# A change to a kernel

A Trainium2 kernel in Tile. Each change is traced through the code before it is run; then its result is given, and at the end why.

## The inputs

From the reference program:

~~~python
D_MODEL = 1024
BATCH = 1
SEQ = 1024
DEPTH = 2
DEC_BATCH = 1
DEC_SEQ = 64
PAST_LEN = 1024
CHUNK = 64
N_EVEN = (DEPTH + 1) // 2
N_ODD = DEPTH // 2
D_POOL = D_MODEL // 2
POOL_WINDOWS = (2, 4, 8, 16)
N_POOL_GROUPS = len(POOL_WINDOWS)
POOL_GROUP = D_POOL // N_POOL_GROUPS
POOL_STATE = max(POOL_WINDOWS) - 1
D_RNN = D_MODEL // 2
N_RNN_BLOCKS = 8
RNN_BLOCK = D_RNN // N_RNN_BLOCKS
CONV_WIDTH = 4
RG_C = 8.0
HEAD_DIM = 64
N_Q_HEADS = D_MODEL // HEAD_DIM
N_KV_HEADS = 4
GROUP = N_Q_HEADS // N_KV_HEADS
WINDOW = 128
N_MEM = 256
N_MEM_HEADS = 4
MEM_HEAD_DIM = D_MODEL // N_MEM_HEADS
D_FF = 4 * D_MODEL
EPS = 1e-6
NEG_INF = -1e30
kernel_name = 'hybrid_stream_pool_rglru_swa_step'
~~~

The reference program's inputs, by name, type and shape:

~~~text
x_prompt: float32 [1, 1024, 1024]
x_sample: float32 [1, 64, 1024]
state_pool: float32 [1, 1, 15, 512]
state_conv: float32 [1, 1, 3, 512]
state_lru: float32 [1, 1, 512]
cache_swa_k: float32 [1, 1, 128, 4, 64]
cache_swa_v: float32 [1, 1, 128, 4, 64]
cache_mem_k: float32 [2, 1, 256, 4, 256]
cache_mem_v: float32 [2, 1, 256, 4, 256]
mem_prompt: float32 [1, 256, 1024]
norm_mix: float32 [2, 1024]
norm_cross: float32 [2, 1024]
norm_mem: float32 [2, 1024]
norm_mlp: float32 [2, 1024]
norm_final: float32 [1024]
w_in_even: float32 [1, 1024, 1536]
conv_w: float32 [1, 4, 512]
conv_b: float32 [1, 512]
w_rg_a: float32 [1, 8, 64, 64]
b_rg_a: float32 [1, 512]
w_rg_x: float32 [1, 8, 64, 64]
b_rg_x: float32 [1, 512]
rg_lambda: float32 [1, 512]
pool_w: float32 [1, 4, 128, 128]
pool_scale: float32 [1, 512]
w_out_even: float32 [1, 1024, 1024]
w_qkv_odd: float32 [1, 1024, 1536]
attn_sinks: float32 [1, 16]
w_o_odd: float32 [1, 1024, 1024]
w_mq: float32 [2, 1024, 1024]
w_mk: float32 [2, 1024, 1024]
w_mv: float32 [2, 1024, 1024]
w_mo: float32 [2, 1024, 1024]
w_up: float32 [2, 1024, 4096]
w_down: float32 [2, 4096, 1024]
~~~

## The kernel

This version passes the check below. Parts that the changes do not touch are left out, as marked.

~~~python
from contextlib import ExitStack
import concourse.bass as bass
import concourse.tile as tile
from concourse import mybir
from concourse.masks import make_identity
F32 = mybir.dt.float32
F32R = mybir.dt.float32r
AF = mybir.ActivationFunctionType
OP = mybir.AluOpType
AX = mybir.AxisListType
D = 1024
KC = D // 128
NT1 = 512
NT2 = 576
T = NT1 + NT2
WIDTH = (NT1, NT2)
# ... lines 17 to 26 left out
U11, U21, U22, T1, T2, T3, T4, U12 = range(8)
S2, S3, S4, S1 = range(4)
SEVEN = [
    ((0, 0), U11, ((0, 0), (0, 1), (1, 0), (1, 1)), "add"),
    ((1, 1), T4, ((1, 0),), "subtract"),
    (S3, T3, ((1, 0), (1, 1)), "add"),
    (S1, T1, ((0, 1), (1, 1)), "add"),
    (S2, T2, ((0, 1), (1, 0), (1, 1)), "add"),
    (S4, U22, ((0, 1),), "add"),
    ((0, 1), U21, ((0, 0),), "add"),
]
TH = T // 2
def body(ctx, tc, I, O):
# ... lines 40 to 44 left out
    def f32(ap):
        return ap.bitcast(F32)
# ... lines 47 to 50 left out
    hpp = ctx.enter_context(tc.tile_pool(name="hpp", bufs=8))
    nrm = ctx.enter_context(tc.tile_pool(name="nrm", bufs=1))
    scr = ctx.enter_context(tc.tile_pool(name="scr", bufs=1, space=bass.MemoryType.DRAM))
# ... lines 54 to 64 left out
    def cols(w, c0, n, k0=0, nk=KC):
        ncols = w.shape[-1]
        return [(slice(0, 128), None, dram(w, k0 * 128 * ncols + c0, [[ncols, 128], [128 * ncols, nk], [1, n]]))]
    def q_cols(w, p, g):
        ncols = w.shape[-1]
        return [(slice(0, 128), h, dram(w, (8 * p + 4 * h + g) * 64, [[ncols, 128], [128 * ncols, KC], [1, 64]]))
                for h in range(2)]
    def o_rows(w, n):
        ncols = w.shape[-1]
        out = []
        for h in range(2):
            for p in range(2):
                src = dram(w, (8 * p + 4 * h) * 64 * ncols + n * 128, [[ncols, 64], [64 * ncols, 4], [1, 128]])
                out.append((slice(64 * h, 64 * h + 64), p, src))
        return out
    plan = []
    for l in range(2):
        for j in range(4):
            for c in range(2):
                plan.append((("mk", l, 2 * j + c), "n", cols(I["w_mk"][l], (2 * j + c) * 128, 128)))
            for i in range(2):
                plan.append((("mv", l, j, i), "d", cols(I["w_mv"][l], j * 256, 256, 4 * i, 4)))
    def plan_dense(w, order, tag):
        for n in order:
            plan.append(((tag, n), "n", cols(w, n * 128, 128)))
    IN_ORDER = [4, 8, 0, 5, 9, 1, 6, 10, 2, 7, 3, 11]
    def plan_cross(l):
        for s in range(2):
            plan_dense(I["w_mq"][l], range(8), ("mq", l, s))
            plan_dense(I["w_mo"][l], range(8), ("mo", l, s))
    def plan_mlp(l):
        stops.append(len(plan))
        w = I["w_down"][l]
        for m, (q, *_) in enumerate(SEVEN):
            for g in range(8):
                if isinstance(q, int):
                    src = sums[l][g][:, q]
                else:
                    src = dram(w, (4 * g + q[1]) * 128 * D + q[0] * 512, [[D, 128], [256 * D, 2], [1, 512]])
                plan.append((("down", l, m, g), "s", [(slice(0, 128), None, src)]))
    stops = []
    sums = [[scr.tile([128, 4, 2, 512], F32, name=f"sums{l}_{g}") for g in range(8)] for l in range(2)]
    plan_dense(I["w_in_even"][0], IN_ORDER, ("in", 0))
    plan_dense(I["w_in_even"][0], IN_ORDER[:3], ("in", 1))
    plan_dense(I["w_out_even"][0], range(8), ("out", 0))
    plan_dense(I["w_in_even"][0], IN_ORDER[3:], ("in", 1))
    plan_dense(I["w_out_even"][0], range(8), ("out", 1))
    plan_cross(0)
    plan_mlp(0)
    for s in range(2):
        plan_dense(I["w_qkv_odd"][0], (8, 9, 10, 11), ("kv", s))
        for pg in range(8):
            plan.append(((("q", s), pg), "q", q_cols(I["w_qkv_odd"][0], pg // 4, pg % 4)))
        for n in range(8):
            plan.append(((("wo", s), n), "o", o_rows(I["w_o_odd"][0], n)))
    plan_cross(1)
    plan_mlp(1)
    class Weights:
        def __init__(self):
            self.loaded, self.split, self.used = 0, 0, 0
# ... lines 125 to 127 left out
        def load(self):
            if self.loaded >= self.stop or self.staged >= self.room:
                return False
            key, kind, pieces = plan[self.loaded]
            self.staged += 1
            st = wst.tile([128, 1024], F32, tag="st", name="st")
            for rows, part, src in pieces:
                if kind == "n":
                    dst = st.rearrange("p (k n) -> p k n", n=128)
                elif kind == "d":
                    dst = st.rearrange("p (k n) -> p k n", n=256)
                elif kind == "s":
                    dst = st.rearrange("p (k n) -> p k n", n=512)
                elif kind == "q":
                    dst = st.rearrange("p (k h n) -> p k h n", h=2, n=64)[:, :, part]
                else:
                    dst = st.rearrange("p (q k n) -> p q k n", q=2, n=128)[rows, part]
                nc.sync.dma_start(dst, src)
            self.stage[self.loaded] = st
            self.loaded += 1
            return True
        def do_split(self):
            st = self.stage.pop(self.split)
            key, kind, pieces = plan[self.split]
# ... lines 152 to 155 left out
            act.activation(wt[:, 0], st, AF.Copy)
            dve.tensor_tensor(wt[:, 1], st, f32(wt[:, 0]), OP.subtract)
            self.tiles[self.split] = wt
            self.staged -= 1
            self.split += 1
        def ahead(self, n=2):
            while self.split < min(self.used + n, self.stop):
                while self.load():
                    pass
                if plan[self.split][1] == "s" and self.more is None:
                    return
                self.do_split()
            while self.load():
                pass
        def resume(self, l, room):
            self.stop, self.room = (stops + [len(plan)])[l + 1], room
        def get(self, key):
            assert plan[self.used][0] == key, (plan[self.used][0], key)
            if self.used not in self.tiles:
                self.ahead()
            wt = self.tiles.pop(self.used)
            self.used += 1
# ... lines 178 to 187 stand in the diff
            small, big = [], []
            for k in ks:
                h, l = rhs(k)
                wh, wl = wt[:, 0, k, c0:c0 + 128], wt[:, 1, k, c0:c0 + 128]
                small += [(wl, h), (wh, l)]
                big.append((wh, h))
            terms += small + big
        product(ps, terms, [])
    def split(h, l, src, on_act=True):
        if on_act:
            act.activation(h, src, AF.Copy)
        else:
            dve.tensor_copy(h, src)
        dve.tensor_tensor(l, src, f32(h), OP.subtract)
    class Pair:
        def __init__(self, whole=True):
            self.h, self.l = [], []
            if whole:
                self.more()
                self.more()
        def more(self):
            self.h.append(hpp.tile([128, 4, NT2], F32R, tag="hp", name="hpH"))
            self.l.append(hpp.tile([128, 4, NT2], F32R, tag="hp", name="hpL"))
        def at(self, c, c0=0, n=None, rows=slice(0, 128)):
            n = NT2 - c0 if n is None else n
            return (self.h[c // 4][rows, c % 4, c0:c0 + n], self.l[c // 4][rows, c % 4, c0:c0 + n])
        def rhs(self, c0, n):
            return lambda k: self.at(k, c0, n)
# ... lines 216 to 225 left out
    x = [[xpool.tile([128, WIDTH[s]], F32, name=f"x{s}_{c}") for c in range(KC)] for s in range(2)]
    class Norm:
        def __init__(self, s, g, pair=True, plain=False):
            self.s, self.g, self.plain = s, g, plain
            self.n = WIDTH[s]
            self.rc = self.rb = None
            self.count = 0
            self.pair = Pair() if pair and not plain else None
            self.out = None if pair else [hpp.tile([128, 4, NT2], F32, tag="hp", name="yT") for _ in range(2)]
            if pair or plain:
                self.ss = nrm.tile([128, NT2], F32, tag="ss", name="ss", bufs=1)
            else:
                self.ss = hpp.tile([128, 4, NT2], F32, tag="hp", name="ssT")[:, 0]
        def chunk(self, c):
            xc, n = x[self.s][c], self.n
            g = gcol[:, c, self.g:self.g + 1]
            if self.plain:
                pass
            elif self.pair is not None:
                h, l = self.pair.at(c, 0, n)
                act.activation(h, xc, AF.Copy, scale=g)
                dve.scalar_tensor_tensor(l, xc, g, f32(h), OP.mult, OP.subtract)
            else:
                act.activation(self.out[c // 4][:, c % 4, :n], xc, AF.Copy, scale=g)
            self.count += 1
            if self.count == 1:
                act.activation(self.ss[:, :n], xc, AF.Square)
            else:
                sq = nrm.tile([128, NT2], F32, tag="sq", name="sq", bufs=1)
                act.activation(sq[:, :n], xc, AF.Square)
                dve.tensor_tensor(self.ss[:, :n], self.ss[:, :n], sq[:, :n], OP.add)
        def columns(self, bank=t_bank):
# ... lines 258 to 265 left out
            self.rc = nrm.tile([128, 8], F32, tag="rc", name="rc", bufs=2)
            rc = self.rc
            for m, b0, b1 in ((128, 0, 4), (64, 4, nb)):
                if b1 > b0:
                    dve.tensor_scalar(rc[:m, b0:b1], ps[:m, b0:b1], 1.0 / D, EPS, op0=OP.mult, op1=OP.add)
                    pool.tensor_tensor(rc[:m, b0:b1], rc[:m, b0:b1], mhalf[:m, b0:b1], OP.pow)
        def rows(self, bank=t_bank):
            if self.rb is not None:
# ... lines 274 to 276 left out
            self.rb = nrm.tile([128, NT2], F32, tag="rb", name="rb", bufs=2)
# ... lines 278 to 280 left out
            act.activation(self.rb[:, :512], ps, AF.Copy)
            if n > 512:
                ps = bank()
                pe.transpose(ps[:, :64], self.rc[:64, 4:5].to_broadcast([64, 128]), ident[:64, :64])
                act.activation(self.rb[:, 512:n], ps[:, :64], AF.Copy)
    def load_vectors(p):
        v1 = p.tile([NCOL, D], F32, name="v1")
        for i, nm in ((G_MEM, "norm_mem"), (G_MIX, "norm_mix"), (G_CROSS, "norm_cross"), (G_MLP, "norm_mlp")):
            pool.dma_start(v1[i:i + 2], I[nm])
        pool.dma_start(v1[G_FIN:G_FIN + 1], I["norm_final"][None, :])
        v2 = p.tile([NV, 512], F32, name="v2")
        for i, ap in ((V_CONVW, I["conv_w"][0]), (V_CONVB, I["conv_b"]), (V_BA, I["b_rg_a"]), (V_BX, I["b_rg_x"]),
                      (V_LAM, I["rg_lambda"]), (V_PSC, I["pool_scale"]), (V_SCONV, I["state_conv"][0, 0]),
                      (V_SLRU, I["state_lru"][0]), (V_SPOOL, I["state_pool"][0, 0])):
            pool.dma_start(v2[i:i + ap.shape[0]], ap)
        raw = p.tile([128, 16], F32, name="sinks")
        pool.dma_start(raw, dram(I["attn_sinks"], 0, [[0, 128], [1, 16]]))
        for h in range(2):
            dve.tensor_copy(sink[64 * h:64 * h + 64, 0], raw[64 * h:64 * h + 64, h::2])
# ... lines 300 to 302 left out
        ps = t_bank()
# ... lines 304 to 306 left out
        ps = t_bank()
# ... lines 308 to 310 left out
    def load_x(s):
        xp = I["x_prompt"][0]
        xs = I["x_sample"][0]
        nat = []
        for b in range(4):
            if b % 2 == 0:
                t = hpp.tile([128, 4, NT2], F32, tag="hp", name="xn").rearrange("p a b -> p (a b)")
            nat.append(t[:, b % 2 * D:b % 2 * D + D])
            pool.dma_start(nat[b], xp[START[s] + 128 * b:START[s] + 128 * b + 128, :])
        if s:
            t = hpp.tile([128, 4, NT2], F32, tag="hp", name="xn").rearrange("p a b -> p (a b)")
            nat.append(t[:, :D])
            pool.dma_start(nat[4][:64], xs)
        yield
        for c in range(KC):
# ... lines 326 to 328 left out
            act.activation(x[s][c][:, :512], ps, AF.Copy)
# ... lines 330 to 333 left out
            yield
    kvd = {}
    def memory_load(p):
        mn = p.tile([128, 2, D], F32, name="memn")
        gm = p.tile([2, D], F32, name="memg")
        nc.sync.dma_start(gm, I["norm_mem"])
        nc.sync.dma_start(mn[:, 0], I["mem_prompt"][0, :128])
        W.load()
        nc.sync.dma_start(mn[:, 1], I["mem_prompt"][0, 128:])
        W.load()
        ps = t_bank()
# ... lines 345 to 349 left out
        for b in range(2):
            for c in range(KC):
                at = 256 * (c % 2) + 128 * b
                pe.transpose(banks[c // 2][:, at:at + 128], mn[:, b, c * 128:(c + 1) * 128], ident)
        return mn, banks, gT
    def factors(p, mn):
        ms = p.tile([128, 2], F32, name="mems")
        junk = hpp.tile([128, 4, NT2], F32, tag="hp", name="junk").rearrange("p a b -> p (a b)")[:, :D]
        for b in range(2):
            act.activation(junk, mn[:, b], AF.Square, accum_out=ms[:, b:b + 1])
        dve.tensor_scalar(ms, ms, 1.0 / D, EPS, op0=OP.mult, op1=OP.add)
        pool.tensor_tensor(ms, ms, mhalf[:, :2], OP.pow)
        rb = p.tile([128, 256], F32, name="memrb")
        ps = mm_bank()
        for b in range(2):
            pe.transpose(ps[:, 128 * b:128 * b + 128], ms[:, b:b + 1].to_broadcast([128, 128]), ident)
        act.activation(rb, ps[:, :256], AF.Copy)
        return ms, rb
    def memory_kv(p, mn, banks, gT):
        mT = p.tile([128, KC, 256], F32, name="memT")
        for l in range(2):
            mh = p.tile([128, KC, 256], F32R, tag="mh", name="mh", bufs=1)
            ml = p.tile([128, KC, 256], F32R, tag="ml", name="ml", bufs=1)
            for c in range(KC):
                g = gT[:, c, l:l + 1]
                src = mT[:, c] if l else banks[c // 2][:, 256 * (c % 2):256 * (c % 2) + 256]
                act.activation(mh[:, c], src, AF.Copy, scale=g)
                dve.scalar_tensor_tensor(ml[:, c], src, g, f32(mh[:, c]), OP.mult, OP.subtract)
                if l == 0 and c % 2:
                    dve.tensor_copy(mT[:, c - 1:c + 1].rearrange("p a b -> p (a b)"), banks[c // 2])
            if l == 0:
                ms, rb = factors(p, mn)
            for j in range(4):
                kT = p.tile([128, 2, 256], F32, tag="kT", name="kT", bufs=2)
                nat = p.tile([128, 2, 256], F32, tag="mnat", name="mnat", bufs=3)
                for c in range(2):
                    wt = W.get(("mk", l, 2 * j + c))
                    ps = mm_bank()
                    dense(ps[:, :256], wt, 0, KC, lambda k: (mh[:, k], ml[:, k]))
                    dve.tensor_tensor(kT[:, c], ps[:, :256], rb, OP.mult)
                    W.ahead()
# ... lines 391 to 395 left out
                act.activation(nat.rearrange("p a b -> p (a b)"), pt, AF.Copy)
                pool.dma_start(O["mem_k_p"][l, 0, :, j, :].rearrange("(m p) d -> p m d", p=128), nat)
                kvd[l, 0, j] = scr.tile([128, 2, 256], F32, name=f"kT{l}_{j}")
# ... lines 399 to 401 left out
                for i in range(2):
                    wt = W.get(("mv", l, j, i))
                    for b in range(2):
                        for k in range(4):
                            h, lo = (t[:, 4 * i + k, b * 128:b * 128 + 128] for t in (mh, ml))
                            terms = ((lo, wt[:, 0, k]), (h, wt[:, 1, k]), (h, wt[:, 0, k]))
# ... lines 408 to 416 left out
    class Mixer:
# ... lines 418 to 472 left out
        def scaled(self, dst, pad, s, b, ps, rb):
            b0, bn = b
            for o, n, q in self.pieces(s):
                lo, hi = max(o, b0), min(o + n, b0 + bn)
                if lo < hi:
                    at = lo + pad * (q + 1)
                    dve.tensor_tensor(dst[:, at:at + hi - lo], ps[:, lo - b0:hi - b0], rb[:, lo:hi], OP.mult)
# ... lines 480 to 485 left out
        def project(self, s, norm):
            rb = None
            for idx, n in enumerate(IN_ORDER):
# ... lines 489 to 494 left out
                if idx == 0:
                    norm.rows()
                    rb = norm.rb
# ... lines 498 to 525 left out
        def rnn_chunk(self, s, c, U, job):
# ... lines 527 to 583 left out
            while job.gate is None:
                yield "wait"
# ... lines 586 to 588 left out
            while not self.open[s]:
                yield "wait"
# ... lines 591 to 596 left out
        def pool_chunk(self, s, g, U):
# ... lines 598 to 609 left out
            for k in range(g + 1):
                nxt = p.tile([128, 606], F32, tag=f"A{k % 2}", name=f"A{k % 2}", bufs=1)
                st = 1 << k
                dve.tensor_tensor(nxt[:, lo + st:L], cur[:, lo + st:L], cur[:, lo:L - st], OP.add)
                cur, lo = nxt, lo + st
                if k % 2:
                    yield
            yield
            d = p.tile([128, NT2], F32, tag="d", name="d", bufs=1)
            win = 2 << g
            for o, n, q in self.pieces(s):
                at = o + 15 * (q + 1)
                dve.scalar_tensor_tensor(d[:, o:o + n], cur[:, at:at + n], 1.0 / win, U[:, at:at + n], OP.mult,
                                         OP.subtract)
            if s == 0:
                dve.tensor_tensor(d[:, :16], cur[:, 15:31], self.invc[:, g], OP.mult)
                dve.tensor_tensor(d[:, :16], d[:, :16], U[:, 15:31], OP.subtract)
# ... lines 627 to 629 left out
            split(dh[:, :n], dl[:, :n], d[:, :n])
            yield
            while not self.open[s]:
                yield "wait"
# ... lines 634 to 636 left out
            for b0, bn in BLOCKS[s]:
                ps = s_bank()
                product(ps[:, :bn], [(pl[:, g], dh[:, b0:b0 + bn]), (ph[:, g], dl[:, b0:b0 + bn])],
                        [(ph[:, g], dh[:, b0:b0 + bn])])
                yh, yl = y.at(g, b0, bn)
                act.activation(yh, ps[:, :bn], AF.Copy, scale=sc)
                dve.scalar_tensor_tensor(yl, ps[:, :bn], sc, f32(yh), OP.mult, OP.subtract)
            yield
        def states(self):
            p = self.p
            for q, suffix in ((0, "p"), (1, "s")):
# ... lines 648 to 651 left out
                act.activation(o, ps[:19], AF.Copy)
# ... lines 653 to 657 left out
    class Queue:
        def __init__(self):
            self.jobs = []
        def add(self, job):
            self.jobs.append(job)
        def step(self, n=1):
            for _ in range(n):
                for job in list(self.jobs):
                    said = next(job.gen, "end")
# ... lines 667 to 671 left out
        def drain(self):
            while self.jobs:
                self.step()
    def project_back(s, key, pair, queue=None, order=None, spare=0, then=None):
        for n in range(8):
            wt = W.get((key, n))
            for b0, bn in BLOCKS[s]:
# ... lines 679 to 681 left out
                dve.tensor_tensor(xs, xs, ps[:, :bn], OP.add)
            W.ahead()
# ... lines 684 to 687 left out
    def cross(l, s, norm, p, then):
# ... lines 689 to 691 left out
        def load_kv(j, which, q):
            if j < 4 and q <= s:
# ... lines 694 to 700 left out
                else:
                    cache = I[("cache_mem_k", "cache_mem_v")[which]]
# ... lines 703 to 709 left out
                split(h, lo, src)
                kvt[j, which, q] = t
        def query(j):
            qh = p.tile([128, 2, NT2], F32R, tag="qh", name="qh", bufs=1)
            ql = p.tile([128, 2, NT2], F32R, tag="ql", name="ql", bufs=1)
            for c in range(2):
                wt = W.get((("mq", l, s), 2 * j + c))
                pss = []
                for b0, bn in BLOCKS[s]:
                    ps = mm_bank()
                    dense(ps[:, :bn], wt, 0, KC, norm.pair.rhs(b0, bn))
                    pss.append((b0, bn, ps))
                if j == 0 and c == 0:
                    norm.rows()
                W.ahead()
                for b0, bn, ps in pss:
                    q32 = p.tile([128, 512], F32, tag="q32", name="q32", bufs=1)
                    dve.scalar_tensor_tensor(q32[:, :bn], ps[:, :bn], 1.0 / 16.0, norm.rb[:, b0:b0 + bn], OP.mult,
                                             OP.mult)
                    split(qh[:, c, b0:b0 + bn], ql[:, c, b0:b0 + bn], q32[:, :bn])
                if c == 0:
                    yield
            st["q", j] = (qh, ql)
        groups = [(0, [(0, 128), (128, 128)]), (0, [(256, 128), (384, 128)])]
        if s:
            groups.append((1, [(512, 64)]))
        def scores(j):
            qh, ql = st["q", j]
            ps_of = []
            for q, bl in groups:
                kv = kvt[j, 0, q]
                ps = s_bank()
                for i, (t0, m) in enumerate(bl):
                    small, big = [], []
                    for c in range(2):
                        a, b = qh[:, c, t0:t0 + m], ql[:, c, t0:t0 + m]
                        small += [(b, kv[:, 0, c]), (a, kv[:, 1, c])]
                        big.append((a, kv[:, 0, c]))
                    product(ps[:m, i * 256:(i + 1) * 256], small, big)
# ... lines 749 to 759 left out
                ps_of.append(pr)
            st["p", j] = ps_of
        def flip(j):
            prs = st.pop(("p", j))
            t = p.tile([128, 2, 2, NT2], F32R, tag="tp", name="tp", bufs=1)
            for m in range(2):
# ... lines 766 to 768 left out
                split(t[:, 0, m, :512], t[:, 1, m, :512], pt)
            if s:
# ... lines 771 to 773 left out
                split(t[:, 0, :, 512:], t[:, 1, :, 512:], pt[:, :128].rearrange("p (m t) -> p m t", m=2))
            st["t", j] = t
        def values(j):
# ... lines 777 to 780 left out
            for c in range(2):
                kv = kvt[j, 1, 0]
                ps = mm_bank()
                small, big = [], []
                for k in range(2):
                    vh, vl = (kv[:, i, k, c * 128:(c + 1) * 128] for i in range(2))
                    a, b = (t[:, i, k, :512] for i in range(2))
                    small += [(vl, a), (vh, b)]
                    big.append((vh, a))
                product(ps, small, big)
                oh, ol = o.at(2 * j + c, 0, 512)
                split(oh, ol, ps)
            if s:
                kv = kvt[j, 1, 1]
                ps = mm_bank()
                for c in range(2):
                    at = 128 * c
                    terms = []
                    for k in range(2):
                        vh, vl = (kv[:, i, k, c * 128:(c + 1) * 128] for i in range(2))
                        terms += [(ps[:, at:at + 128].rearrange("p (i t) -> p i t", i=2), vh, t[:, :, k, 512:]),
                                  (ps[:, at + 64:at + 128], vl, t[:, 0, k, 512:])]
                    for i, (dst, a, b) in enumerate(terms):
                        pe.matmul(dst, a, b, start=i == 0, stop=i == len(terms) - 1)
                o32 = p.tile([128, 2, 2, 64], F32, tag="o32", name="o32", bufs=1)
                act.activation(o32.rearrange("p c i t -> p (c i t)"), ps[:, :256], AF.Copy)
                pool.tensor_tensor(o32[:, :, 0], o32[:, :, 0], o32[:, :, 1], OP.add)
                for c in range(2):
                    oh, ol = o.at(2 * j + c, 512, 64)
                    split(oh, ol, o32[:, c, 0])
        for which, q in ((0, 0), (0, 1), (1, 0), (1, 1)):
            load_kv(0, which, q)
        for j in range(4):
            q = query(j)
            next(q)
            if j:
                load_kv(j, 1, 0)
                flip(j - 1)
            next(q, None)
            load_kv(j + 1, 0, 0)
            if j:
                values(j - 1)
# ... lines 823 to 845 stand in the diff
        t = hpp.tile([128, 4, NT2], F32R, tag="hp", name="uhl").rearrange("p a b -> p (a b)")
        h, lo = (t[:, 2 * TH * i:2 * TH * i + 2 * TH] for i in range(2))
        split(h, lo, ur.rearrange("p a b -> p (a b)"))
        return t[:, :4 * TH].rearrange("p (i k t) -> p i k t", i=2, k=2)
    def operands(s, g, nm, raw, ops, alloc):
        h = WIDTH[s] // 2
        def scaled(dst, k0, t):
# ... lines 853 to 892 stand in the diff
                if r == 2:
                    order = [1, 2, 6, 5, 4, 3, 7]
                elif r + 1 == len(self.rounds):
                    order = [1, 6, 5, 2, 4, 7, 3]
                self.slots += [(r, m) for m in order]
            first, last = {}, {}
            for i, (r, m) in enumerate(self.slots):
                w = 7 * self.rounds[r][0] + STREAM.index(WT[m])
                first.setdefault(w, i)
# ... lines 902 to 908 stand in the diff
            self.wp, self.st = [], {}
        def load(self, k, odd):
            if k < len(self.streams):
                st = wst.tile([128, 1024], F32, tag="st", name="st")
                w, n = I["w_up"][self.l], 2 * self.streams[k] + odd
                nc.sync.dma_start(st.rearrange("p (k n) -> p k n", n=128), cols(w, n * 128, 128)[0][2])
                self.st[k, odd] = st
        def weights(self, w):
            k, j = divmod(w, 7)
            name = STREAM[j]
            even, odd = self.st[k, 0], self.st[k, 1]
            lo, hi = slice(0, 512), slice(512, 1024)
            src = {"A22": odd[:, hi], "A11": even[:, lo], "S2": even[:, lo], "S1": odd[:, hi], "A12": even[:, hi],
                   "S3": odd[:, lo], "S4": even[:, hi]}[name]
            if len(self.wp) == j:
                if j % 2 == 0:
                    self.pair = wpp.tile([128, 2, 1024], F32R, tag="wp", name="wp") if j < 6 else self.one
                self.wp.append(self.pair[:, :, 512 * (j % 2):512 * (j % 2) + 512])
            split(self.wp[j][:, 0], self.wp[j][:, 1], src)
            if name == "A11":
                pool.tensor_tensor(odd[:, hi], odd[:, lo], odd[:, hi], OP.add)
                pool.tensor_tensor(odd[:, lo], even[:, lo], odd[:, lo], OP.subtract)
                pool.tensor_tensor(even[:, lo], odd[:, hi], even[:, lo], OP.subtract)
            elif name == "A12":
                pool.tensor_tensor(even[:, hi], even[:, hi], even[:, lo], OP.subtract)
            elif name == "S3":
# ... lines 935 to 941 stand in the diff
                    W.resume(self.l, 3)
                    W.ahead()
        def first(self, n):
            if n == 5:
                self.load(0, 1)
                self.load(0, 0)
                self.load(1, 1)
            if n >= 5:
                for i in [i for i in sorted(self.at) if i <= 0]:
                    while self.at[i] and (self.at[i][0] // 2 <= n - 5 or n == 7):
                        self.weights(self.at[i].pop(0))
        def run(self, ops, bufs, us, hook):
            banks, cs, done = {}, {}, set()
            def add(to, a, b, op=OP.add):
                dve.tensor_tensor(to, b, a, op)
            flow = [("p1", (1,), lambda u, m: act.activation(u[:, 1], m[1], AF.Copy)),
                    ("c11", (2, "p1"), lambda u, m: add(u[:, 0], u[:, 1], m[2])),
                    ("u2", (6, "p1"), lambda u, m: add(u[:, 3], u[:, 1], m[6])),
                    ("u3", (7, "u2", "c11"), lambda u, m: add(u[:, 1], u[:, 3], m[7])),
                    ("c22", (5, "u3"), lambda u, m: add(u[:, 2], u[:, 1], m[5])),
                    ("u4", (5, "u3"), lambda u, m: add(u[:, 3], u[:, 3], m[5])),
                    ("c21", (4, "c22"), lambda u, m: dve.tensor_tensor(u[:, 1], u[:, 1], m[4], OP.subtract)),
                    ("c12", (3, "u4"), lambda u, m: add(u[:, 3], u[:, 3], m[3])),
                    ("end", ("c11", "c22", "c21", "c12"), None)]
            def finish(r):
                k, s = self.rounds[r]
                n, q = WIDTH[s] // 2, self.streams[k]
                u = cs.pop(r)[:, :, :n]
                if not sums_of_u:
                    sums_of_u.extend(nrm.tile([128, NT2], F32, tag=tag, name=tag, bufs=1) for tag in ("ss", "sq"))
                t = [a[:, n * i:n * i + n] for a in sums_of_u for i in range(2)]
                act.activation(u, u, AF.Relu)
# ... lines 974 to 996 stand in the diff
                small, big = [], []
                for c in range(4):
# ... lines 999 to 1005 stand in the diff
                        if make is None:
                            finish(r)
                        else:
                            make(cs[r][:, :, :n], {t: banks[r, t] for t in takes if isinstance(t, int)})
            for todo in store:
                nc.sync.dma_start(*todo)
    def mlp(l, back, nm, last):
        g = G_MLP + l
        up = Up(l)
        us = [scr.tile([128, 7, 2, TH], F32, name=f"u{l}_{i}") for i in range(8)]
        def wide(name, dtype=F32):
            return hpp.tile([128, 4, NT2], dtype, tag="hp", name=name).rearrange("p a b -> p (a b)")
        def raws(s):
            h = WIDTH[s] // 2
            pairs = [t[:, :8 * h].rearrange("p (i c t) -> p i c t", i=2, c=4) for t in map(wide, ("rc", "ra", "rb"))]
            raw = {b: pairs[i // 2][:, i % 2] for i, b in enumerate(("T1", "T2", "B11", "B12", "B22", "B21"))}
            raw["T4"] = raw["B11"]
            return raw
        def operand(b):
            return wide(b, F32R).rearrange("p (i k t) -> p i k t", i=2, k=4)
        with phase(f"mlp{l}") as outer:
            up.one = outer.tile([128, 2, 512], F32R, name="wp7")
            one = outer.tile([128, 1152], F32, name="uC2")
            held = ExitStack()
            p = held.enter_context(phase(f"up{l}"))
            ops = [{b: p.tile([128, 2, 4, 256], F32R, name=f"{b}_{l}") for b in BT.values()}, {}]
            raw = raws(0)
            raw["T3"] = wide("rd")[:, :1024].rearrange("p (c t) -> p c t", c=4)
            make = operands(0, g, nm, raw, ops[0], None)
            def then(n):
                for _ in range(2):
                    next(make, None)
                up.first(n)
            project_back(**back, then=then)
            for _ in make:
                pass
            nm1 = Norm(1, g, plain=True)
            for c in range(KC):
                nm1.chunk(c)
            raw1 = raws(1)
            raw1["T3"] = one.rearrange("p (c t) -> p c t", c=4)
            for b in ("B11", "T2", "T1", "B21"):
                ops[1][b] = operand(b)
            two = wide("uC")
            bufs = [two[:, :1152], two[:, 1152:], one]
# ... lines 1051 to 1077 stand in the diff
    def mlp_down(l, us, ready, last, p):
        steps = [(m, h) for m in range(7) for h in range(2)]
        banks = {}
        def evacuate(m, s, c):
            to, sign = SEVEN[m][2:]
            h = WIDTH[s] // 2
            ps = banks.pop((s, c))
            for half in range(2):
                ts = [t for hh, t in to if hh == half]
                xs = x[s][c + 4 * half]
                if len(ts) == 2:
                    xs = xs.rearrange("p (a t) -> p a t", a=2)
                    dve.tensor_tensor(xs, xs, ps[:, :h].unsqueeze(1).to_broadcast([128, 2, h]), getattr(OP, sign))
                elif ts:
                    xs = xs[:, h * ts[0]:h * ts[0] + h]
                    dve.tensor_tensor(xs, xs, ps[:, :h], getattr(OP, sign))
        for i, (m, half) in enumerate(steps):
            after = steps[i + 1] if i + 1 < len(steps) else None
            end = after is None
            wts = [W.get(("down", l, m, 4 * half + g)) for g in range(4)]
            uts = [ready.pop((m, 4 * half + g)) for g in range(4)]
            for s in range(2):
                n, c0 = WIDTH[s] // 2, 256 * s
                if end:
                    finish = last(s)
                    next(finish)
                for c in range(4):
# ... lines 1105 to 1107 left out
                    for g in range(4):
                        for k in range(2):
                            wh, wl = (wts[g][:, j, k, 128 * c:128 * c + 128] for j in range(2))
                            uh, ul = (uts[g][:, j, k, c0:c0 + n] for j in range(2))
                            first = half == 0 and g == 0 and k == 0
                            pe.matmul(ps, wl, uh, start=first, stop=False)
# ... lines 1114 to 1117 left out
                    if after is not None and s == 0:
                        W.ahead(c + 1)
                        g = 4 * after[1] + c
                        ready[after[0], g] = load_u(us, p, after[0], g)
                    if end:
                        next(finish, None)
    class Window:
        def __init__(self, p):
            self.p = p
            self.k = [[p.tile([128, 128 + NT2], F32R, name=f"k{i}_{a}") for i in range(2)] for a in range(2)]
# ... lines 1128 to 1136 left out
        def put(self, b, src, rows=slice(0, 128), which=slice(0, 2)):
            at = slice(0, 3, 2) if which == slice(0, 2) else slice(2 * which.start, 2 * which.start + 1)
            h, l = (self.block(b)[rows, part].rearrange("p i (a d) -> p i a d", d=64)[:, :, at] for part in range(2))
            split(h, l, src[rows, :, which])
        def caches(self):
            p = self.p
            ck, cv = I["cache_swa_k"][0, 0], I["cache_swa_v"][0, 0]
# ... lines 1144 to 1151 left out
            self.put(9, v4, which=slice(0, 1))
# ... lines 1153 to 1156 left out
            self.put(10, v4, slice(0, 64), slice(1, 2))
            self.put(9, v4, slice(64, 128), slice(1, 2))
# ... lines 1159 to 1161 left out
            split(self.ck[0].rearrange("p a b -> p (a b)"), self.ck[1].rearrange("p a b -> p (a b)"), pt[:, :256])
        def project(self, s, norm):
            p = self.p
            n = WIDTH[s]
            rb = None
# ... lines 1167 to 1172 left out
            for i in range(4):
                wt = W.get((("kv", s), 8 + i))
                pss = []
                for b0, bn in BLOCKS[s]:
                    ps = mm_bank()
                    dense(ps[:, :bn], wt, 0, KC, norm.pair.rhs(b0, bn))
                    pss.append((b0, bn, ps))
                if i == 0:
                    norm.rows()
                    rb = norm.rb
                W.ahead()
                wide = p.tile([128, 64 + NT2], F32, tag="r", name="kv32", bufs=2)
                r = wide[:, 64:]
                for b0, bn, ps in pss:
                    dve.tensor_tensor(r[:, b0:b0 + bn], ps[:, :bn], rb[:, b0:b0 + bn], OP.mult)
                if i < 2:
                    split(self.k[i][0][:, t0:t0 + n], self.k[i][1][:, t0:t0 + n], r[:, :n])
                else:
                    dve.memset(wide[:, :64], 0.0)
                    vt.append(wide)
# ... lines 1193 to 1199 left out
            for b in range(5):
# ... lines 1201 to 1210 left out
                if last:
                    self.put(4 * s + 4, src, slice(0, 64), slice(1, 2))
                    if s:
                        self.put(10, src, slice(0, 64), slice(0, 1))
                        self.put(10, src, slice(64, 128), slice(1, 2))
                elif b == 0 and s:
                    self.put(4, src, which=slice(0, 1))
                    self.put(4, src, slice(64, 128), slice(1, 2))
# ... lines 1219 to 1222 left out
            for pg in range(8):
                wt = W.get((("q", s), pg))
                for b0, bn in (((0, 512),), ((0, 320), (320, 256)))[s]:
# ... lines 1226 to 1228 left out
                    dve.scalar_tensor_tensor(q32[:, :bn], ps[:, :bn], 0.125, rb[:, b0:b0 + bn], OP.mult, OP.mult)
                    h, lo = (self.queries(a, pg // 4)[:, b0 // 64:(b0 + bn) // 64, pg % 4] for a in (self.q.h, self.q.l))
                    split(h, lo, q32[:, :bn].rearrange("p (n t) -> p n t", t=64))
                W.ahead()
# ... lines 1233 to 1237 left out
        def store(self, ps, nm):
            p = self.p
            nat = p.tile([128, 256], F32, tag="nat", name="nat", bufs=1)
            act.activation(nat, ps[:, :256], AF.Copy)
            pool.dma_start(O[nm + "_p"][0, 0].rearrange("m k d -> m (k d)"), nat)
            nat = p.tile([128, 256], F32, tag="nat", name="nat", bufs=1)
            act.activation(nat[:64], ps[:64, 256:512], AF.Copy)
# ... lines 1245 to 1257 left out
        def scores(self, j):
            n, i = j["n"], j["i"]
            blk = n - 8 * (n >= 8)
            j["s"] = [s_bank()[:, :384].rearrange("p (g m) -> p g m", g=2) for _ in range(2)]
            for sv, a, (lo, hi) in zip(j["s"], self.turns(n), self.valid(n)):
                rows = slice(64 * a, 64 * a + 64)
                if n == 16:
                    keys = [(0, 128, *(t[rows, i] for t in self.ck)), (128, 64, *(t[rows, 640:] for t in self.k[i]))]
                else:
                    k0 = 64 * blk if n >= 8 else max(0, 64 * n - 128)
                    keys = [(lo, hi - lo, *(t[rows, k0:k0 + hi - lo] for t in self.k[i]))]
                for gp in range(2):
                    qh, ql = (self.queries(t, i)[rows, blk, 2 * gp:2 * gp + 2] for t in (self.q.h, self.q.l))
                    for c0, m, kh, kl in keys:
                        product(sv[:, gp, c0:c0 + m], [(ql, kh), (qh, kl)], [(qh, kh)])
        def maxima(self, j):
            n, i, p = j["n"], j["i"], self.p
            mx, es = (p.tile([128, 4], F32, tag=nm, name=nm, bufs=3) for nm in ("mx", "es"))
            cs = slice(4 * i, 4 * i + 4)
            for f, (lo, hi) in enumerate(self.valid(n)):
                dve.tensor_reduce(mx[:, 2 * f:2 * f + 2], j["s"][f][:, :, lo:hi], axis=AX.X, op=OP.max, negate=True)
            dve.tensor_tensor(mx, mx, nsink[:, n % 2, cs], OP.min)
            dve.tensor_tensor(es, mx, sink[:, n % 2, cs], OP.add)
            j["mx"], j["es"] = mx, es
        def exponentials(self, j):
# ... lines 1283 to 1285 left out
            for f, (lo, hi) in enumerate(self.valid(n)):
                if n == 1:
                    act.activation(pr[:, :, 192 * f:192 * f + 64], j["s"][f][:, :, lo:lo + 64], AF.Copy, scale=0.0)
# ... lines 1289 to 1319 left out
        def spread(self, j):
# ... lines 1321 to 1328 left out
            for f, a in enumerate(self.turns(n)):
                if blocks[2 + f] is not None:
                    rows = slice(64 * f, 64 * f + 64)
# ... lines 1332 to 1341 left out
        def values(self, j):
# ... lines 1343 to 1345 left out
            def add(vh, vl, ts):
# ... lines 1347 to 1350 left out
            for f, a in enumerate(self.turns(n)):
                if n:
                    v, cs = self.block(blocks[f]), slice(64 * a, 64 * a + 128)
# ... lines 1354 to 1371 left out
        def step(self, t):
            def at(k):
# ... lines 1374 to 1406 left out
    def phase(name):
        return tc.tile_pool(name=name, bufs=1, reuse_waits="tile")
# ... lines 1409 to 1430 left out
    def main():
# ... lines 1432 to 1443 left out
        with phase("mixer") as p:
            q = Queue()
            mx = Mixer(p, q)
            first = mx.project(0, norm)
# ... lines 1448 to 1527 left out
~~~

## The check

Each version is built for the chip and then run in the instruction-level simulator with its race detector on. The run must end, and the outputs must be finite and agree with the reference within bounds. A version can fail by a data race, a semaphore race, a deadlock, NaN or inf, wrong values, a read of memory that it has not written, or a refusal by the build. The simulator fills memory that was never written with NaN and refuses most reads of bytes that still belong to an earlier tile. Tile gives a tile its slot at its first write; tiles of one tag take their slots in the order in which the code first writes them, while other ready work may be reordered; a deadlock over slots is found when the kernel is built.

## Change 1, to the kernel above

~~~diff
--- before.py
+++ after.py
@@ -178,10 +178,12 @@
             n = {"d": 256, "s": 512}.get(plan[self.used - 1][1], 128)
             return wt.rearrange("p a (k n) -> p a k n", n=n)
     W = Weights()
-    def product(ps, small, big):
+    def product(ps, small, big, in_order=False):
         terms = small + big
         for i, (a, b) in enumerate(terms):
-            pe.matmul(ps, a, b, start=i == 0, stop=i == len(terms) - 1)
+            m = pe.matmul(ps, a, b, start=i == 0, stop=i == len(terms) - 1)
+            if in_order:
+                tc.keep_in_program_order(m)
     def dense(ps, wt, c0, nk, rhs, order=None):
         terms = []
         for ks in order or [range(nk)]:
@@ -823,23 +825,10 @@
                 load_kv(j, 1, 1)
             scores(j)
             load_kv(j + 1, 0, 1)
-            for q in range(2):
-                weights_sums(l, 8 * s + 2 * j + q, p)
         flip(3)
         values(3)
         then()
         return dict(s=s, key=("mo", l, s), pair=o, order=[range(6), range(6, 8)], spare=4 - 2 * s)
-    def weights_sums(l, q, p):
-        a = p.tile([128, 4, 512], F32, tag="quarters", name="quarters", bufs=1)
-        for i in range(2):
-            nc.sync.dma_start(a[:, 2 * i:2 * i + 2],
-                              I["w_down"][l][256 * q + 128 * i:256 * q + 128 * i + 128]
-                              .rearrange("p (h n) -> p h n", h=2))
-        pool.tensor_tensor(a[:, 3], a[:, 1], a[:, 3], OP.add)
-        pool.tensor_tensor(a[:, 1], a[:, 0], a[:, 1], OP.subtract)
-        pool.tensor_tensor(a[:, 0], a[:, 3], a[:, 0], OP.subtract)
-        pool.tensor_tensor(a[:, 2], a[:, 2], a[:, 0], OP.subtract)
-        nc.sync.dma_start(sums[l][q // 2][:, :, q % 2], a)
     def load_u(us, p, m, g):
         ur = p.tile([128, 2, TH], F32, tag="ur", name="ur", bufs=3)
         nc.sync.dma_start(ur, us[g][:, SEVEN[m][1]])
@@ -853,40 +842,46 @@
             for c in range(4):
                 dve.scalar_tensor_tensor(dst[:, c], x[s][k0 + c][:, t * h:t * h + h], gcol[:, k0 + c, g:g + 1],
                                          nm.rb[:, t * h:t * h + h], OP.mult, OP.mult)
-        def parts(b):
+        def parts(b, engine=dve):
             if b not in ops:
                 ops[b] = alloc(b)
-            split(ops[b][:, 0], ops[b][:, 1], raw[b])
+            act.activation(ops[b][:, 0], raw[b], AF.Copy)
+            engine.tensor_tensor(ops[b][:, 1], raw[b], f32(ops[b][:, 0]), OP.subtract)
         scaled(raw["B11"], 0, 0)
+        yield
+        parts("B11")
+        yield
+        scaled(raw["B21"], 4, 0)
+        yield
+        parts("B21")
         yield
         scaled(raw["B12"], 0, 1)
         yield
         dve.tensor_tensor(raw["T1"], raw["B12"], raw["B11"], OP.subtract)
-        parts("B11")
         yield
         scaled(raw["B22"], 4, 1)
         yield
-        scaled(raw["B21"], 4, 0)
+        dve.tensor_tensor(raw["T2"], raw["B22"], raw["T1"], OP.subtract)
+        pool.tensor_tensor(raw["T3"], raw["B22"], raw["B12"], OP.subtract)
         yield
-        pool.tensor_tensor(raw["T3"], raw["B22"], raw["B12"], OP.subtract)
-        dve.tensor_tensor(raw["T2"], raw["B22"], raw["T1"], OP.subtract)
         parts("T2")
         yield
+        parts("T1")
+        yield
         dve.tensor_tensor(raw["T4"], raw["T2"], raw["B21"], OP.subtract)
-        for b in ("B21", "T1", "T4", "B22", "T3"):
-            parts(b)
-            yield
+        yield
+        parts("T4")
+        yield
+        parts("B22", pool)
+        parts("T3", pool)
     WT = dict(zip((1, 2, 3, 4, 5, 6, 7), ("A11", "A12", "S4", "A22", "S1", "S2", "S3")))
     BT = dict(zip((1, 2, 3, 4, 5, 6, 7), ("B11", "B21", "B22", "T4", "T1", "T2", "T3")))
     STREAM = ["A22", "A11", "S2", "S1", "A12", "S3", "S4"]
     class Up:
         def __init__(self, l):
             self.l = l
-            self.streams = [0, 1, 0] + list(range(2, 16)) + [14]
-            self.rounds = [(0, 0), (1, 0), (1, 1), (2, 1)]
-            for k in range(3, 17):
-                self.rounds += [(k, 0), (k, 1)] if self.streams[k] != 14 else [(k, 0)]
-            self.rounds.append((17, 1))
+            self.streams = [15] + list(range(16))
+            self.rounds = [(0, 0)] + [(k, s) for k in range(1, 16) for s in range(2)] + [(16, 1)]
             self.slots = []
             for r, (k, s) in enumerate(self.rounds):
                 order = [4, 1, 2, 6, 7, 5, 3]
@@ -902,7 +897,7 @@
                 last[w] = i
             self.at, before, count = {}, -9, 7 * len(self.streams)
             for w in range(count):
-                wanted = min(first[v] for v in range(w, min(w + 7, count))) - 5
+                wanted = min(first[v] for v in range(w, min(w + 7, count))) - 9
                 before = max(before, last.get(w - 7, -9) + 1, wanted)
                 assert before <= first[w], (w, before, first[w])
                 self.at.setdefault(before, []).append(w)
@@ -935,7 +930,8 @@
                 self.load(k + 1, 0)
                 if k + 1 == len(self.streams):
                     W.resume(self.l, 2)
-                    W.ahead()
+                    while W.load():
+                        pass
             elif name == "S4":
                 self.load(k + 2, 1)
                 if k + 1 == len(self.streams):
@@ -974,23 +970,46 @@
                 act.activation(u, u, AF.Square)
                 pool.tensor_tensor(t[0], u[:, 3], u[:, 0], OP.subtract)
                 pool.tensor_tensor(t[2], u[:, 2], u[:, 3], OP.subtract)
-                pool.tensor_tensor(t[1], u[:, 2], t[0], OP.subtract)
-                pool.tensor_tensor(t[3], t[1], u[:, 1], OP.subtract)
+                dve.tensor_tensor(t[1], u[:, 2], t[0], OP.subtract)
+                dve.tensor_tensor(t[3], t[1], u[:, 1], OP.subtract)
                 to = us[q // 2][:, :, q % 2, 256 * s:256 * s + n]
                 store.append((to[:, U11:U22 + 1], u[:, :3]))
                 for j, a in enumerate(sums_of_u):
                     store.append((to[:, T1 + 2 * j:T1 + 2 * j + 2], a[:, :2 * n].rearrange("p (i t) -> p i t", i=2)))
             store, sums_of_u = [], []
+            quarters = []
+            def weights_sums(i):
+                piece, turn = divmod(i, 6)
+                if i < 0 or piece >= 32:
+                    return
+                q, at = piece // 2, slice(256 * (piece % 2), 256 * (piece % 2) + 256)
+                if not quarters:
+                    quarters.extend(nrm.tile([128, NT2], F32, tag="rb", name="quarters", bufs=2)[:, :512]
+                                    .rearrange("p (h n) -> p h n", h=2) for _ in range(2))
+                (a11, a21), (a12, a22) = ((t[:, 0], t[:, 1]) for t in quarters)
+                if turn == 0:
+                    for j, t in enumerate(quarters):
+                        rows = I["w_down"][self.l][256 * q + 128 * j:256 * q + 128 * j + 128]
+                        nc.sync.dma_start(t, rows.rearrange("p (h n) -> p h n", h=2)[:, :, at])
+                elif turn == 3:
+                    pool.tensor_tensor(a22, a21, a22, OP.add)
+                    pool.tensor_tensor(a21, a11, a21, OP.subtract)
+                    pool.tensor_tensor(a11, a22, a11, OP.subtract)
+                    pool.tensor_tensor(a12, a12, a11, OP.subtract)
+                elif turn == 5:
+                    for j, t in enumerate(quarters):
+                        nc.sync.dma_start(sums[self.l][q // 2][:, 2 * j:2 * j + 2, q % 2, at], t)
             for i, (r, m) in enumerate(self.slots):
                 for w in self.at.get(i, []):
                     self.weights(w)
                 hook(i)
                 k, s = self.rounds[r]
                 n = WIDTH[s] // 2
-                cs.setdefault(r, bufs[r % 3])
+                cs.setdefault(r, bufs[r if r < 2 else (0, 2, 1)[(r - 2) % 3]])
                 if i % 7 == 4:
                     while store:
                         nc.sync.dma_start(*store.pop(0))
+                weights_sums(i - 24)
                 ps = {1: mm_bank, 2: mm_bank, 4: t_bank}.get(m, s_bank)()[:, :n]
                 banks[r, m] = ps
                 wt, b = self.wp[STREAM.index(WT[m])], ops[s][BT[m]]
@@ -999,7 +1018,7 @@
                     wh, wl = (wt[:, part, 128 * c:128 * c + 128] for part in range(2))
                     small += [(wl, b[:, 0, c]), (wh, b[:, 1, c])]
                     big.append((wh, b[:, 0, c]))
-                product(ps, small, big)
+                product(ps, small, big, i == 0)
                 for name, takes, make in flow:
                     if (r, name) not in done and all((r, t) in (banks if isinstance(t, int) else done) for t in takes):
                         done.add((r, name))
@@ -1051,27 +1070,26 @@
             bufs = [t.rearrange("p (i t) -> p i t", i=4) for t in bufs]
             engines = {mybir.EngineType.SP, mybir.EngineType.Pool, mybir.EngineType.PE}
             ready, pools = {}, {}
+            make1 = operands(1, g, nm1, raw1, ops[1], operand)
             def hook(i):
-                r, m = up.slots[i]
+                r, n = divmod(i, 7)
                 if i == 3:
                     nm1.columns()
                 elif i == 5:
                     nm1.rows()
-                    for _ in operands(1, g, nm1, raw1, ops[1], operand):
-                        pass
-                if r + 1 == len(up.rounds) and i % 7 == 0:
+                if 5 <= i < 24:
+                    next(make1, None)
+                if r + 2 == len(up.rounds) and n == 0:
                     held.close()
                     pools["down"] = held.enter_context(phase(f"down{l}"))
                     W.more = pools["down"]
-                if r + 1 == len(up.rounds) and 1 <= i % 7 <= 4:
-                    n = len(ready)
-                    ready[0, n] = load_u(us, pools["down"], 0, n)
+                if r + 1 == len(up.rounds) and n:
+                    W.ahead(min(n, 4))
+                    if n < 5:
+                        ready[0, n - 1] = load_u(us, pools["down"], 0, n - 1)
             with tc.manual_schedule(engines=engines):
                 up.run(ops, bufs, us, hook)
             p = pools["down"]
-            while len(ready) < 4:
-                n = len(ready)
-                ready[0, n] = load_u(us, p, 0, n)
             mlp_down(l, us, ready, last, p)
             W.more = None
             held.close()
~~~

### Trace

1. The diff, hunk by hunk.
   - `product` gains `in_order`; when set, each matmul goes to `tc.keep_in_program_order`.
   - `cross` loses `weights_sums` (tag `quarters`, pool `p`, writes to `sums`).
   - `operands.parts` always uses ACT for the high part and DVE or Pool for the low part. The yield order is new.
   - `Up`: `streams` and `rounds` are new, and prefetch is 9 slots instead of 5.
   - At S3 of the last stream, `W.ahead()` becomes a bare load loop.
   - `finish`: t[1] and t[3] move from Pool to DVE.
   - A new `weights_sums(i - 24)` uses two `nrm` tiles of tag `rb`.
   - `cs` picks buffers by `(0, 2, 1)`.
   - `hook`: `make1` advances one step per slot, the down pool opens one round earlier, and `W.ahead` and `load_u` run in the last round.

2. Coverage of rounds. `streams = [15] + list(range(16))` has 17 entries. Rounds are (0,0), then (1..15, both s), then (16,1): 32 rounds, 224 slots. Chunk 15 gets s=0 in round 0 and s=1 in round 31; chunks 0..14 get both from k=1..15. Each (q, s) is stored once. Round 2 is still (1,1), so the special order for `r == 2` still meets the first s=1 round.

3. Does the assert `before <= first[w]` hold with 9?
   - Stream 0: `before` is -8,-8,-7,-7,-7,-5,-3. All are ≤ 0, so `first` pops them by n=7.
   - Stream 1 (last uses of stream 0 are A22 0, A11 1, S2 3, S1 5, A12 2, S3 4, S4 6): `before` is 1,2,4,6,6,6,7, against first uses 7,8,10,12,9,11,13.
   - Stream 2 follows round 2, whose slots are A11 14, A12 15, S2 16, S1 17, A22 18, S4 19, S3 20. `before` is 19 five times, then 21, 21; first uses are 21,22,24,26,23,25,27.
   - Stream 3: 29,30,32,34,34,34,35, needed at 35,36,38,40,37,39,41.
   - Stream 16: 211,212,214,216,216,216,217, needed at 221,217,218,219,220,222,223.
   The assert holds, and each split is emitted after the old reader, through `last.get(w - 7, -9) + 1`.

4. Raw weight tiles. `first(5)` loads odd 0, even 0, odd 1; S3 of stream 0 loads even 1 and S4 loads odd 2. `weights(7)` at slot 1 therefore finds both its tiles. The stream's in-place Pool arithmetic is unchanged.

5. Is every s=1 operand present before its matmul? `hook` steps `make1` at 5..23. B11 is made at 6, B21 at 8, T2 at 13, T1 at 14, T4 at 16, B22 and T3 at 17. Round 2 needs B11 at 14, B21 15, T2 16, T1 17, T4 18, B22 19, T3 20. `hook(i)` precedes the `ops[s][BT[m]]` lookup, so nothing is missing. `nm1.rows()` runs in the same hook before the first step, so `nm.rb` exists.

6. Values of the new order. T1 = B12 - B11, T2 = B22 - T1, T3 = B22 - B12, T4 = T2 - B21, as before. `raw["T4"]` aliases B11, but it is written after `parts("B11")` and after T1. B22 and B12 are read for T3 before any slot is reused.

7. Can `hpp`, with 8 slots, lock? First writes run uC (slot 1), ra (5), B11 (6), rb (7), B21 (8), rc (10), T2 (13), T1 (14): exactly eight.
   - T4 at 16 needs a ninth. rc holds T1 and T2, whose last readers are `parts("T1")` at 14 and the T4 subtraction at 15, so rc is free.
   - B22 at 17 takes ra, last read by `parts("T4")` at 16.
   - T3 takes rb, last read by the Pool subtraction of `parts("B22", pool)` just before. Raw T3 lies in `one`, not in `hpp`.
   Every wait points backward in code, so the ordered queues of SP, Pool and PE form no ring with it.

8. Buffers of `cs`: rounds 0,1,2,3,4,5 use 0,1,0,2,1,0. Round 0's stores go out at slot 11 and round 2 first writes u at slot 14. Round 1 stores at 18 and round 4 starts at 28. `one` carries raw T3 until 17 and first serves round 3 at 21. The orders are dependencies that Tile tracks on those tiles.

9. `quarters`: tag `rb` has two slots, both taken at slot 24. Earlier holders are the s=0 factor, last read in `operands(0)`, and `nm1.rb`, last read at slot 11 by `scaled(raw["B22"], 4, 1)`. Nothing later in the run writes another `rb`. Views are 512 of 576 columns, shape [128,2,256]. Does the arithmetic match? Old a0,a1,a2,a3 are a11,a21,a12,a22; the four operations agree, and the store to `2 * j:2 * j + 2` agrees. Indices 0..191 give 32 pieces, so the last store is at slot 215. Reads of `sums` start at m=2 of `SEVEN`; m=0 and 1 read `w_down` itself, so all pieces are emitted first.

10. `finish` on two engines: t[1] needs Pool's t[0], and t[3] needs t[1]; Tile sets those semaphores. `sums_of_u` takes `ss` and `sq`; `nm1.columns()` at slot 3 is the last user of `ss`, before slot 6.

11. Closing `up` at slot 210: `ops[0]` serves s=0 only, and the last such round is 29, slots 203..209. Rounds 30 and 31 are s=1. The down pool therefore takes no live bytes.

12. Last round. S3 at 216 has room 2 and loads without splitting; S4 at 217 has room 3 and splits with `W.more` already set. `load_u` at 218..221 needs four `hpp` slots; round 31's order [1,6,5,2,...] ends B11 at 217, T2 at 218, T1 at 219, B21 at 220, each one slot before its request. The third `ur` buffer is reused after the first split, which waits only on slot 217. Lines 152 to 155, with the tile for kind "s", are left out; four gets are required by `mlp_down` anyway.

13. Legality. The Pool low parts have both operands and output in SBUF; the Trainium skill bars GpSimd only from PSUM in this respect. It does not say anything of an F32R output from Pool. PSUM bank choice per m is unchanged. `keep_in_program_order` acts on slot 0's matmuls, on a queue that `manual_schedule` already keeps in order inside its region, though not against what was traced before it; its definition is not printed.

14. Weighing: no certain fault was found. The riskiest access is operand T4 taking a ninth `hpp` slot, closed by `dve.tensor_tensor(raw["T4"], raw["T2"], raw["B21"], OP.subtract)`, which ends the use of rc. The remaining doubt is a builder refusal around the new ordering call or a Pool F32R write. The forecast is a pass.

Verdict before the run: it passes the check (chance of passing: 80 in 100).

### Result

The version passed the check. It also gave the right result on a Trainium2 chip.

## Why change 1 passed

A near version produced NaN or inf:

~~~text
NonfiniteError: u0_0_6221 has 36864 nan elements, 26.47058823529412%
~~~

From that version to this one:

~~~diff
--- before.py
+++ after.py
@@ -881,5 +881,5 @@
         def __init__(self, l):
             self.l = l
-            self.streams = list(range(16)) + [0]
+            self.streams = [15] + list(range(16))
             self.rounds = [(0, 0)] + [(k, s) for k in range(1, 16) for s in range(2)] + [(16, 1)]
             self.slots = []
@@ -931,5 +931,6 @@
                 if k + 1 == len(self.streams):
                     W.resume(self.l, 2)
-                    W.ahead()
+                    while W.load():
+                        pass
             elif name == "S4":
                 self.load(k + 2, 1)
@@ -986,5 +987,5 @@
                     quarters.extend(nrm.tile([128, NT2], F32, tag="rb", name="quarters", bufs=2)[:, :512]
                                     .rearrange("p (h n) -> p h n", h=2) for _ in range(2))
-                (a11, a12), (a21, a22) = ((t[:, 0], t[:, 1]) for t in quarters)
+                (a11, a21), (a12, a22) = ((t[:, 0], t[:, 1]) for t in quarters)
                 if turn == 0:
                     for j, t in enumerate(quarters):
@@ -998,5 +999,5 @@
                 elif turn == 5:
                     for j, t in enumerate(quarters):
-                        nc.sync.dma_start(sums[self.l][q // 2][:, j:4:2, q % 2, at], t)
+                        nc.sync.dma_start(sums[self.l][q // 2][:, 2 * j:2 * j + 2, q % 2, at], t)
             for i, (r, m) in enumerate(self.slots):
                 for w in self.at.get(i, []):
@@ -1005,5 +1006,5 @@
                 k, s = self.rounds[r]
                 n = WIDTH[s] // 2
-                cs.setdefault(r, bufs[r % 3])
+                cs.setdefault(r, bufs[r if r < 2 else (0, 2, 1)[(r - 2) % 3]])
                 if i % 7 == 4:
                     while store:
~~~

The easiest break is the early down load in the last round. `ready[0, n - 1] = load_u(us, pools["down"], 0, n - 1)` is emitted at slots 218 to 221. It reads us[0] to us[3], that is, chunks 0 to 7 for both s. The last round, slots 217 to 223, is (16, 1). Its result is stored only by `for todo in store:` after the loop. `self.streams = [15] + list(range(16))` makes that chunk 15, which goes to us[7]. That tile is loaded later, inside `mlp_down`. Chunks 0 to 7 are stored long before.

The near version has `list(range(16)) + [0]`, so its last round is chunk 0, s=1, written to us[0] at k plane 0, columns 256 to 543. `load_u` for us[0] is emitted before that store.

The message fits exactly. One load covers 128 × 2 × 544 = 139264 elements. The missing piece is 128 × 288 = 36864, which is 26.47%, in `u0_0`, layer 0, tile 0. The rule comes from the check: memory never written holds NaN. Tile cannot order a read after a write that the code emits later.

The trace in hindsight. The forecast was right, but the deciding risk was not closed. Step 2 found that chunk 15 takes s=1 in round 31 and that each (q, s) is stored once. It did not ask whether us[0] to us[3] are complete before slots 218 to 221. Step 12 examined those loads only for slots.

Step 12 is false in "The third `ur` buffer is reused after the first split": with `bufs=3`, the fourth load reuses the first buffer. The prefetch slots, operand times and the 32 rounds recount correctly.

Step 14 named T4 taking a ninth `hpp` slot as riskiest. Its closing line is sound, but the near failure lay elsewhere. The pass settles the doubts about `keep_in_program_order` and a Pool F32R output. Step 12 left the weight tile for kind "s" to unprinted lines.

To carry over. When a change reorders the chunks a producer loop makes and a consumer's first loads are issued inside its last round, check which chunk that round stores and that none of the early loads reads it.
